# A change to a kernel

A Trainium2 kernel in raw Bass. Each change is traced through the code before it is run; then its result is given, and at the end why.

## The inputs

From the reference program:

~~~python
D_MODEL = 1024
BATCH = 1
SEQ = 256
DEPTH = 2
DEC_BATCH = 8
DEC_SEQ = 1
PAST_LEN = 256
PAGE_SIZE = 128
N_A_LAYERS = DEPTH // 2
N_B_LAYERS = DEPTH - N_A_LAYERS
N_DENSE = (DEPTH + 1) // 2
N_MOE = DEPTH // 2
GLA_HEADS = 4
GLA_KEY_DIM = D_MODEL // 2
GLA_VAL_DIM = D_MODEL
GLA_DK = GLA_KEY_DIM // GLA_HEADS
GLA_DV = GLA_VAL_DIM // GLA_HEADS
GLA_GATE_RANK = 16
GLA_GATE_NORM = 16.0
GLA_CHUNK = 64
GLA_IN_DIM = 2 * GLA_KEY_DIM + 2 * GLA_VAL_DIM + GLA_GATE_RANK
SB_HEADS = 16
SB_HEAD_DIM = D_MODEL // SB_HEADS
SB_QBLOCK = 128
SB_BIAS_INIT = -7.0
D_FF = 2816
N_EXPERTS = 8
TOP_K = 2
D_FF_EXPERT = 3584
EPS = 1e-6
kernel_name = "yoco_gla_stickbreaking_adaln_decoder_step"
~~~

The reference program's inputs, by name, type and shape:

~~~text
x_prompt: float32 [1, 256, 1024]
x_sample: float32 [8, 1, 1024]
cache_k: float32 [20, 128, 16, 64]
cache_v: float32 [20, 128, 16, 64]
state_gla: float32 [1, 8, 4, 128, 256]
page_table: int32 [8, 2]
c_prompt: float32 [1, 1024]
c_sample: float32 [8, 1024]
ada_w: float32 [2, 1024, 6144]
ada_b: float32 [2, 6144]
norm_mix: float32 [2, 1024]
norm_ffn: float32 [2, 1024]
gla_w_in: float32 [1, 1024, 3088]
gla_w_gate2: float32 [1, 16, 512]
gla_b_gate: float32 [1, 512]
gla_norm: float32 [1, 256]
gla_w_out: float32 [1, 1024, 1024]
kv_norm: float32 [1024]
kv_ada_w: float32 [1024, 2048]
kv_ada_b: float32 [2048]
kv_w: float32 [1024, 2048]
sb_w_q: float32 [1, 1024, 1024]
sb_b: float32 [1, 16]
sb_w_out: float32 [1, 1024, 1024]
ffn_w_gate_up: float32 [1, 1024, 5632]
ffn_w_down: float32 [1, 2816, 1024]
moe_w_router: float32 [1, 1024, 8]
moe_b_router: float32 [1, 8]
moe_w_gate_up: float32 [1, 8, 1024, 7168]
moe_w_down: float32 [1, 8, 3584, 1024]
final_norm: float32 [1024]
final_ada_w: float32 [1024, 2048]
final_ada_b: float32 [2048]
~~~

## The kernel

This version passes the check below. Parts that the changes do not touch are left out, as marked.

~~~python
from contextlib import ExitStack
import concourse.bass as bass
from concourse import mybir
ALU = mybir.AluOpType
ACT = mybir.ActivationFunctionType
AX = mybir.AxisListType
F32 = mybir.dt.float32
F32R = mybir.dt.float32r
U32 = mybir.dt.uint32
I32 = mybir.dt.int32
P = 128
D = 1024
# ... lines 13 to 21 left out
GH, DK, DV, C = 4, 128, 256, 64
NCH = TP // C
HALF = C // 2
GR = 16
SH, SD = 16, 64
PAGES = 2
FF, FE, NE = 2816, 3584, 8
FFC, FEC = FF // P, FE // P
DOWN_ROWS = -(-FFC // KC)
EPS = 1e-6
EXP_CAP = 43.0
S0 = 4
RING = 3
UNITS = 4
QUART = 1024
AHEAD = UNITS - 1
CAP = 128
TURN_ROWS_AT, SPLIT_ROWS_AT, GATE_ROWS_AT = 66, 70, 40
TILE = 4096
MIX0, FFN0, MIX1, KV, FFN1, FINAL = range(6)
IN_GLA, IN_GLA_OUT, IN_FFN, IN_Q, IN_KV, IN_SB_OUT = range(6)
IN_OF = {MIX0: IN_GLA, FFN0: IN_FFN, MIX1: IN_Q, KV: IN_KV}
SHORT, SHORT_IN = list(IN_OF), list(IN_OF.values())
LONG_NO = {MIX0: 0, FFN1: 1, FINAL: 2}
ROOT_NO = {MIX0: 0, FFN0: 1, MIX1: 2, FFN1: 3, FINAL: 4}
SHIFT = {MIX0: 0, FFN0: 24, KV: 96, MIX1: 48, FFN1: 72, FINAL: 112}
SCALE = {MIX0: 8, FFN0: 32, KV: 104, MIX1: 56, FFN1: 80, FINAL: 120}
GAIN = {MIX0: 0, FFN0: 16, KV: 32, MIX1: 8, FFN1: 24, FINAL: 40}
# ... lines 50 to 69 stand in the diff
SLOT_AT, BEFORE = [], []
for tile in STREAM:
    SLOT_AT.append(SLOT_AT[TILE_AT[STAYS[tile]]] if tile in STAYS else (SLOT_AT[-1] + 1) % RING if SLOT_AT else 0)
    BEFORE.append(max((n for n, s in enumerate(SLOT_AT[:-1]) if s == SLOT_AT[-1]), default=None))
BASE = SLOT_AT[-1] + 1
LAST_IN = [max(n for n, s in enumerate(SLOT_AT) if s == (BASE + j) % RING) for j in range(RING)]
PER_E = 21
WORK = 13 * 1024 + 96
WORK3 = WORK - 3 * P - SH
SPLIT = [t for t in STREAM if t[0] not in ("k_cache", "v_cache", "ada")]
UNIT_AT = {t: 4 * n for n, t in enumerate(SPLIT)}
LATE = [UNIT_AT[kind, 0] + m for kind in ("gla_in", "gla_out", "sb_out") for m in range(AHEAD)]
NU = 4 * len(SPLIT)
BLOCKS = ([("gla_in", i) for i in range(24)] + [("gla_out", i) for i in range(8)] + [("ffn_up", i) for i in range(44)]
          + [("ffn_down", i) for i in range(8)] + [("sb_q", i) for i in range(8)] + [("kv", i) for i in range(16)]
          + [("sb_out", i) for i in range(8)])
BLOCK_AT = {k: n for n, k in enumerate(BLOCKS)}
BY_ACT = ("gla_in", "kv", "sb_q")
NEVER = -1.0e30
ELSEWHERE = 1000.0
Q_ROWS = 3
# ... lines 91 to 97 stand in the diff
def build(nc, A, O, cap=CAP):
    y_prompt, y_sample, k_prompt, v_prompt, gla_prompt, k_sample, v_sample, gla_sample = O
    ctx = ExitStack()
    with ctx:
        def sb(name, shape, dt=F32):
            return ctx.enter_context(nc.sbuf_tensor(name, shape, dt))
        def sem(name):
            return ctx.enter_context(nc.semaphore(name))
        ring = [sb(f"ring{i}", [P, TILE]) for i in range(RING)]
        x = sb("x", [P, KC, T])
        h = sb("h", [P, KC, T])
        w_hi = [sb(f"w_hi{i}", [P, QUART], F32R) for i in range(UNITS)]
        w_lo = [sb(f"w_lo{i}", [P, QUART], F32R) for i in range(UNITS)]
        mod = sb("mod", [P, P, NC9])
        gain = sb("gain", [P, 6, KC, NC9])
        vec_a = sb("vec_a", [P, P])
        vec_b = sb("vec_b", [P, VEC_B])
        rstd = sb("rstd", [P, T])
        ea = sb("ea", [P, GH, NB])
        top_i = sb("top_i", [P, TT, 8], U32)
        most = sb("most", [P, 1], I32)
        w_router = sb("w_router", [P, KC, NE])
        sb_bias = sb("sb_bias", [P, SH])
        router_bias = sb("router_bias", [P, NE])
        ident = sb("ident", [P, P])
        ones = sb("ones", [P, P])
        neg_after = sb("neg_after", [P, P])
        before = sb("before", [P, P])
# ... lines 126 to 278 left out
        S = {}
# ... lines 280 to 282 left out
        named("consts", "c_zero", "small_loaded", "c_loaded", "x_loaded", "vec_turned", "vec_kept",
              "c_silu", "c_turned", "c_kept",
              "x_turned", "x_kept", "hi_ready", "lo_ready", "unit_used", "ada_done", "ada_copied", "ada_turned",
              "ada_kept", "gains_ready", "squared", "ss_done", "ms_ready", "root_ready", "scaled", "h_ready", "hs_ready",
# ... lines 287 to 323 left out
        for n, (kind, i) in enumerate(STREAM):
            count[SLOT_AT[n]] += 64 if kind in ("k_cache", "v_cache") else 32 if kind == "ffn_up" else 16
            lands.append(count[SLOT_AT[n]])
        LAND0 = list(count)
        def read_out(kind, i):
            if kind == "k_cache":
                return S["z_s_ready"], 2 * i + 2
            if kind == "v_cache":
                return S["opv_done"], STRIPS * (i + 1)
            if kind == "ada":
                return S["ada_done"], STRIPS * (i + 1)
            return S["lo_ready"], UNIT_AT[kind, i] + 4
        def quarter(raw, kind, j, ks=4):
# ... lines 337 to 342 left out
            if kind == "ffn_down":
                return raw[:].rearrange("p (k c) -> p k c", k=KC)[:, 0:ks, j * P:(j + 1) * P]
            return raw[:].rearrange("p (k c) -> p k c", k=KC)[:, :, j * P:(j + 1) * P]
        def unit(v, kind, n, ks=4):
            k, c = {"up": (2, 512), "down": (1, D), "ffn_down": (ks, P)}.get(kind, (KC, P))
            return v[n % UNITS][:, 0:k * c].rearrange("p (k c) -> p k c", k=k)
        def chunks_of(kind, i):
            return min(KC, FFC - KC * (i % DOWN_ROWS)) if kind == "ffn_down" else 4
# ... lines 351 to 375 left out
        def _(eng):
# ... lines 377 to 379 left out
            for n, (kind, i) in enumerate(STREAM):
                dst, landing = ring[SLOT_AT[n]], loaded[SLOT_AT[n]]
                if kind == "ada" and 4 <= i < 4 + NB * PAGES:
# ... lines 383 to 387 left out
                if kind in ("k_cache", "v_cache"):
# ... lines 389 to 394 left out
                if kind == "ada":
# ... lines 396 to 404 left out
                elif kind == "ffn_down":
                    half, r = i // DOWN_ROWS, i % DOWN_ROWS
                    k = chunks_of(kind, i)
                    eng.dma_start(cols8(dst)[:, 0:k, :], rows(A["ffn_w_down"][0], r * D, k, half * 512,
                                                              half * 512 + 512)).then_inc(landing, 16)
                else:
                    w = {"gla_in": A["gla_w_in"][0], "gla_out": A["gla_w_out"][0], "kv": A["kv_w"],
                         "sb_q": A["sb_w_q"][0], "sb_out": A["sb_w_out"][0]}[kind]
# ... lines 413 to 585 left out
        def _(eng):
# ... lines 587 to 601 left out
            def ada_turn(i):
                eng.wait_ge(S["ada_copied"], i + 1)
                for j in range(4):
                    last = eng.transpose(pb[ADA_BANKS[i]][:, j * P:(j + 1) * P], ada_row[:, i % 2, j * P:(j + 1) * P], ident[:])
                last.then_inc(S["ada_turned"], 1)
            def ada_strips(i, half):
                for g in range(STRIPS):
                    k = half * STRIPS + g
                    last = eng.matmul(pb[ADA_BANKS[i]][g * STRIP:(g + 1) * STRIP, :], c_pad[:, k, :],
                                      cols8(slot("ada", i))[:, k, :], start=half == 0, stop=half == 1)
                    if half == 1:
                        last.then_inc(S["ada_done"], 1)
            def ada_whole(i):
                landed(eng, "ada", i)
                ada_strips(i, 0)
                ada_strips(i, 1)
            def ada_behind(m):
                eng.wait_ge(S["ada_kept"], BEHIND_SUMS[m][0])
                for i in BEHIND_SUMS[m]:
                    ada_whole(i)
            def turn_behind(m, i):
                if i < len(BEHIND_SUMS[m]):
                    ada_turn(BEHIND_SUMS[m][i])
            def ada(lo, hi, ends=False):
                for u in range(lo, hi):
                    i, j = u // 4, u % 4
                    if j == 0 and i >= 1 and i in ADA_STARTS:
                        eng.wait_ge(S["ada_kept"], i)
                    elif j == 0 and i >= 2:
                        eng.wait_ge(S["ada_kept"], i - 1)
                    if j == 1:
                        landed(eng, "ada", i)
                    if j % 2 == 1:
                        ada_strips(i, j // 2)
                    if j == 1 and i not in ADA_STARTS:
                        ada_turn(i - 1)
                if ends:
                    ada_turn(hi // 4 - 1)
            eng.wait_ge(S["c_kept"], 1)
            ada(0, 4)
# ... lines 642 to 651 left out
            ada(4, 16, ends=True)
# ... lines 653 to 660 left out
            def project(kind, n_tiles, m, first=0, then=None):
                for i in range(first, n_tiles):
                    for j in range(4):
                        n, u = BLOCK_AT[kind, 4 * i + j], UNIT_AT[kind, i] + j
# ... lines 665 to 720 left out
            def updates(c):
# ... lines 722 to 727 left out
                half = slice(c % 2 * C, c % 2 * C + C)
                for g in range(GH):
                    last = eng.matmul(pb[4 + c % 2 * 2 + g // 2][:, (g % 2) * DV:(g % 2 + 1) * DV],
                                      ktok[half, c // 2, g * DK:(g + 1) * DK], vtok[half, c // 2, g * DV:(g + 1) * DV],
                                      start=True, stop=True)
                last.then_inc(S["u_done"], 1)
            def outputs(t):
                eng.wait_ge(S["state_ready"], 3 + t)
                for g in range(GH):
                    for c in (2 * t, 2 * t + 1):
                        half = slice(c % 2 * C, c % 2 * C + C)
                        last = eng.matmul(pb[4 + 2 * t + g // 2][half, (g % 2) * DV:(g % 2 + 1) * DV], st[half, t * GH + g, :],
                                          vtok[half, t, g * DV:(g + 1) * DV], start=True, stop=c == 0)
                    for c in (2 * t, 2 * t + 1):
                        half = slice(c % 2 * C, c % 2 * C + C)
                        if c > 0:
                            last = eng.matmul(pb[4 + 2 * t + g // 2][half, (g % 2) * DV:(g % 2 + 1) * DV],
# ... lines 745 to 776 left out
            project("gla_in", 6, IN_GLA, first=1, then=lambda i: i in AFTER_IN and AFTER_IN[i][0](*AFTER_IN[i][1:]))
            eng.wait_ge(S["kept_act"], 24)
            ada(16, 20)
            updates(2)
            ada(20, 24)
# ... lines 782 to 784 left out
            ada(24, 28)
            outputs(1)
            outer(1)
            ada(28, 32)
            for b in range(NB):
                outputs_s(b)
                if b + 2 < NB:
                    outer(b + 2)
                if b in (3, 5):
                    turn_o(b // 4)
                if b in BESIDE_STATES:
                    ada(4 * BESIDE_STATES[b], 4 * BESIDE_STATES[b] + 4)
            ada_turn(9)
            eng.wait_ge(S["os_scaled"], 1)
            for a in range(2):
                last = eng.transpose(pb[5][:, a * P:(a + 1) * P], o_s[:, a * P:(a + 1) * P], ident[:])
            last.then_inc(S["os_turned"], 1)
            eng.wait_ge(S["ada_kept"], 10)
            project("gla_out", 2, IN_GLA_OUT)
            sum_squares(FFN0)
            ada_behind(FFN0)
            def behind_up(i):
                turn_behind(FFN0, i)
                if i % 4 == 0 and i // 4 in BESIDE_UP:
                    ada_turn(BESIDE_UP[i // 4])
            for i in range(11):
                if i in BESIDE_UP:
                    eng.wait_ge(S["ada_kept"], BESIDE_UP[i])
                    ada_whole(BESIDE_UP[i])
                project("ffn_up", i + 1, IN_FFN, first=i, then=behind_up)
# ... lines 815 to 821 stand in the diff
                        free_bank(n)
                    wh, wl = unit(w_hi, "ffn_down", u, ks), unit(w_lo, "ffn_down", u, ks)
                    for k in range(ks):
                        f = KC * r + k
                        if half == 0 and j == 0:
                            eng.wait_ge(S["act_ready"], f + 1)
                        last = three(pb[n % 4][:, 0:T], wh[:, k, :], wl[:, k, :], act_hi[:, f, :], act_lo[:, f, :],
                                     f == 0, f == FFC - 1)
                    last.then_inc(S["unit_used"], 1)
            sum_squares(MIX1)
            ada_behind(MIX1)
            project("sb_q", 2, IN_Q, then=lambda i: turn_behind(MIX1, i))
            def turn_kv(i):
                t, q = TURNS[i]
                n = TOK[t]
                eng.wait_ge(S["kept_act"], empt[BLOCK_AT["kv", 4 * q + 3]][1])
                if i >= 2:
                    eng.wait_ge(S["kv_kept"], i - 1)
                for j in range(4):
# ... lines 841 to 854 stand in the diff
                if g >= 2:
                    eng.wait_ge(S["p_exp"], g - 1)
                to = [pb[2 * (g % 2) + a] for a in range(2)]
                heads = [slice(a * SD, (a + 1) * SD) for a in range(2)]
                for a in range(2):
                    eng.matmul(to[a][:, 0:384], sixty_fourth[:], bias_r[:, 2 * g + a:2 * g + a + 1].to_broadcast([P, 384]),
                               start=True, stop=False, skip_group_check=True)
                for a in range(2):
                    eng.matmul(to[a][:, 0:256].rearrange("p (s t) -> p s t", s=2), ident_r[:],
                               never[:].unsqueeze(1).to_broadcast([P, 2, P]), start=False, stop=False, skip_group_check=True)
                for n, (s, t) in enumerate(((0, 0), (1, 1), (0, 1))):
                    for a in range(2):
                        last = eng.matmul(to[a][:, n * P:(n + 1) * P], kvq[heads[a], g, s * P:(s + 1) * P],
                                          kvq[heads[a], 16 + g, t * P:(t + 1) * P], start=False, stop=True,
                                          skip_group_check=True)
                last.then_inc(S["z_done"], 1)
            def later_sums(g):
                eng.wait_ge(S["l_ready"], g + 1)
                lg = l_buf[:, g % 2, :, :]
                for a in range(2):
                    eng.matmul(pb[2 * (g % 2) + a][:, 0:384], neg_after[:], lg[:, a, :], start=False, stop=False,
                               skip_group_check=True)
                for a in range(2):
                    last = eng.matmul(pb[2 * (g % 2) + a][:, 256:384], neg_ones[:], lg[:, a, P:2 * P], start=False, stop=True,
                                      skip_group_check=True)
                last.then_inc(S["rc_done"], 1)
            def values(g):
# ... lines 882 to 891 left out
            def values_s(i):
                landed(eng, "v_cache", i)
# ... lines 894 to 896 left out
                vt = slot("v_cache", i)
# ... lines 898 to 901 left out
                        last = eng.matmul(pb[5][g * STRIP:(g + 1) * STRIP, :], zs[:, page, 2 * i + odd, :], vt[:, lo:lo + 512],
                                          start=page == 0, stop=page == PAGES - 1, skip_group_check=True)
                        if page == PAGES - 1:
                            last.then_inc(S["opv_done"], 1)
            def own_rows(i, done):
                eng.wait_ge(S["own_ready"], i + 1)
                eng.wait_ge(S["hl_ready"], IN_SB_OUT * KC + done)
                for j in range(4):
                    last = eng.matmul(rows_s.rearrange("p (a j) b -> p a j b", a=2)[:, :, j, 2 * i:2 * i + 2],
                                      own_v.rearrange("p h d -> p (h d)")[:, j * P:(j + 1) * P],
                                      sel_own.rearrange("p (a o) -> p a o", a=2), start=True, stop=True, skip_group_check=True)
                last.then_inc(S["os_done_all"], 1)
            eng.wait_ge(S["kept_act"], empt[BLOCK_AT["kv", 15]][1])
            eng.wait_ge(S["att_consts"], 4 + 2 * STRIPS)
            eng.wait_ge(S["bias_ready"], 2)
            G = SH // 2
            z_products(0)
            z_products(1)
            for i in range(9, 12):
                turn_kv(i)
            eng.wait_ge(S["kv_kept"], 12)
            eng.wait_ge(S["qs_kept"], 1)
            for g in range(G + 1):
                if g < G:
                    later_sums(g)
                if g in OWN_DURING and OWN_DURING[g] >= 1:
                    own_rows(OWN_DURING[g] - 1, g - 1)
                if g >= 1:
                    values(g - 1)
                if g in ADA_DURING:
                    ada(4 * ADA_DURING[g], 4 * ADA_DURING[g] + 4, ends=g == G - 1)
                if g + 2 < G:
                    z_products(g + 2)
                if g == 1:
                    eng.wait_ge(S["l_s"], 1)
                    neg = pb[5][:, 0:P].rearrange("p (b h) -> p b h", b=NB), pb[5][:, P:2 * P].rearrange("p (b h) -> p b h", b=NB)
                    eng.matmul(neg[0], neg_after[:], ls[:, 0, :, :], start=True, stop=False, skip_group_check=True)
                    eng.matmul(neg[0], neg_ones[:], ls[:, 1, :, :], start=False, stop=True, skip_group_check=True)
                    eng.matmul(neg[1], neg_after[:], ls[:, 1, :, :], start=True, stop=True, skip_group_check=True).then_inc(S["rcs_done"], 1)
                if g in OWN_DURING:
                    values_s(OWN_DURING[g])
            own_rows(NB // 2 - 1, G)
            eng.wait_ge(S["os_lo"], 1)
            project("sb_out", 2, IN_SB_OUT)
            sum_squares(FFN1)
            eng.wait_ge(S["kept_dve"], empt[-1][1])
            eng.wait_ge(S["ada_kept"], 28)
            ada_whole(28)
            ada_whole(29)
            def turn_h(i):
                t, a = i // 2, i % 2
                if i >= 2:
                    eng.wait_ge(S["h_tok_kept"], i - 1)
                for j in range(4):
                    last = eng.transpose(pb[6 + i % 2][0:TOK[t], j * P:(j + 1) * P], h[:, 4 * a + j, t * P:t * P + TOK[t]], ident[:])
                last.then_inc(S["h_tok_turned"], 1)
            eng.wait_ge(S["hs_ready"], FFN1 + 1)
            for k in range(KC):
                eng.wait_ge(S["h_ready"], LONG_NO[FFN1] * KC + k + 1)
                last = eng.matmul(pb[4][0:NE, 0:T], w_router[:, k, :], h[:, k, :], start=k == 0, stop=k == KC - 1)
            last.then_inc(S["logits_done"], 1)
            ada_turn(28)
            ada_turn(29)
# ... lines 965 to 981 left out
            ada_whole(30)
# ... lines 983 to 989 left out
            ada_whole(31)
            ada_turn(30)
# ... lines 992 to 996 left out
            ada_turn(31)
# ... lines 998 to 1127 left out
        def _(eng):
# ... lines 1129 to 1133 left out
            def split(m, late=False):
                if m >= NU or m in LATE and not late:
                    return
                kind, i = SPLIT[m // 4]
                ks = chunks_of(kind, i)
                if m % 4 == 0:
                    landed(eng, kind, i)
                if m >= UNITS:
                    eng.wait_ge(S["unit_used"], m - UNITS + 1)
                eng.copy(unit(w_hi, kind, m, ks), quarter(slot(kind, i), kind, m % 4, ks)).then_inc(S["hi_ready"], 1)
# ... lines 1144 to 1151 left out
            def ada_copy(i):
                eng.wait_ge(S["ada_done"], STRIPS * (i + 1))
                if i >= 2:
                    eng.wait_ge(S["ada_turned"], i - 1)
                eng.copy(ada_row[:, i % 2, :], pb[ADA_BANKS[i]]).then_inc(S["ada_copied"], 1)
            def first_splits(kind):
                for m in range(AHEAD):
                    split(UNIT_AT[kind, 0] + m, late=True)
            def ada(lo, hi, ends=False):
                for u in range(lo, hi):
                    i, j = u // 4, u % 4
                    if j == 0 and i not in ADA_STARTS:
                        ada_copy(i - 1)
                if ends:
                    ada_copy(hi // 4 - 1)
# ... lines 1167 to 1169 left out
            ada_copy(0)
# ... lines 1171 to 1173 left out
            for i in range(1, 4):
                ada_copy(i)
# ... lines 1176 to 1183 left out
            def norm(m, splits=True, during=(), after=None):
# ... lines 1185 to 1190 left out
                ada(*during or (0, 0))
# ... lines 1192 to 1195 left out
                else:
                    eng.wait_ge(S["unit_used"], UNIT_AT["sb_q", 1] + 4)
                if m in SHORT:
                    eng.wait_ge(S["hs_ready"], m + 1)
                    eng.copy(hh[:, :, TP:T], h[:, :, TP:T]).then_inc(S["hsh_ready"], 1)
                    for k in range(KC):
# ... lines 1202 to 1204 left out
                        if k == 4 and BEHIND_SUMS[m]:
                            ada_copy(BEHIND_SUMS[m][0])
                    for i in BEHIND_SUMS[m][1:]:
                        ada_copy(i)
# ... lines 1209 to 1219 left out
            def block(kind, i):
                u = UNIT_AT[kind, i // 4] + i % 4
                split(u + AHEAD)
                eng.wait_ge(S["unit_used"], u + 1)
                return pb[BLOCK_AT[kind, i] % 4][:, 0:T]
            def split_during(kind, n_tiles, first=0):
                for u in range(4 * first, 4 * n_tiles):
                    split(UNIT_AT[kind, 0] + u + AHEAD)
# ... lines 1228 to 1240 left out
            ends = cum.rearrange("p (u s) t -> p u s t", s=2)[:, :, 1, HALF - 1]
            factors = ((qd, qd), (kd, kd), (qo, qo), (ko, ko),
                       (qe, cum.rearrange("p u t -> p (u t)").rearrange("p (h t) -> p h t", h=GH)),
                       (ke, ke), (dec, ends), (ea[:], la[:, :, TP:T]))
# ... lines 1245 to 1279 left out
            ada(16, 28)
            eng.preload_act_table_set("sqrt_and_others")
            scale_o(0)
            ada(28, 32)
# ... lines 1284 to 1287 left out
            for b in range(NB):
                if b in BESIDE_STATES:
                    ada(4 * BESIDE_STATES[b], 4 * BESIDE_STATES[b] + 4)
                if b in (4, 6):
                    t = b // 6
                    eng.wait_ge(S["o_gated"], 2 * t + 2)
                    eng.copy(by_half(hh, t), by_half(h, t)).then_inc(S["o_hi"], 1)
            ada_copy(9)
            eng.wait_ge(S["os_done"], STRIPS * NB)
            root = ss_o[:, 2 * GH:2 * GH + 1]
            link(eng.activation(o_s, pb[4][:, 0:DV], ACT.Square, accum_out=root))
            eng.activation(root, root, ACT.Sqrt, bias=tiny[:], scale=1.0 / DV).then_inc(S["o_root"], 1)
            eng.wait_ge(S["o_rstd"], 3)
            eng.activation(o_s, pb[4][:, 0:DV], ACT.Copy, scale=root).then_inc(S["os_scaled"], 1)
            eng.wait_ge(S["o_gated"], 6)
            eng.copy(hh[:, :, TP:T], h[:, :, TP:T]).then_inc(S["hh_ready"], KC)
            first_splits("gla_out")
            split_during("gla_out", 2)
            norm(FFN0, after=(S["kept_dve"], empt[BLOCK_AT["gla_out", 7]][1]))
            for i in range(S0):
                eng.wait_ge(S[f"s0_stored{i}"], 16 * len(range(i, NB, S0)))
            eng.wait_ge(S["state_stored"], 16)
            for i in range(FFC + 1):
                if i < FFC:
                    if i % 2 == 0 and i // 2 in BESIDE_UP:
                        ada_copy(BESIDE_UP[i // 2])
                    got = block("ffn_up", 2 * i)
                    if i >= 2:
                        eng.wait_ge(S["kept_dve"], empt[BLOCK_AT["ffn_up", 2 * i - 4]][1])
                    eng.activation(silu_a[:, i % 2, :], got, ACT.Silu).then_inc(S["silu_done"], 1)
                    split(UNIT_AT["ffn_up", i // 2] + i % 2 * 2 + 1 + AHEAD)
# ... lines 1319 to 1325 stand in the diff
                eng.activation(kvq[:, 16 + i, :], block("sb_q", i), ACT.Copy, scale=float(SD) ** -0.5).then_inc(S["kept_act"], 1)
            norm(KV)
            eng.wait_ge(S["qs_turned"], 1)
            eng.copy(qs_tok[:, 0:512], pb[4][0:NB, :])
            eng.copy(qs_tok[:, 512:D], pb[5][0:NB, :]).then_inc(S["qs_kept"], 1)
            def keep_kv(i):
                t, q = TURNS[i]
                eng.wait_ge(S["kv_turned"], i + 1)
                eng.copy(kvtok[0:TOK[t], t, q * 512:(q + 1) * 512], pb[6 + i % 2][0:TOK[t], :]).then_inc(S["kv_kept"], 1)
            for i in range(16):
                eng.copy(kvq[:, i, :], block("kv", i)).then_inc(S["kept_act"], 1)
                if i - 1 in TURN_AFTER:
                    keep_kv(TURN_AFTER[i - 1])
            eng.preload_act_table_set("natural_log_exp_and_others")
            for i in range(8, 12):
                keep_kv(i)
            z_banks = lambda g: psum[:, 2 * (g % 2) * 512:(2 * (g % 2) + 2) * 512].rearrange("p (a c) -> p a c", a=2)[:, :, 0:384]
            def soft(g):
                eng.wait_ge(S["z_done"], g + 1)
                if g >= 2:
                    eng.wait_ge(S["rc_done"], g - 1)
                lg = l_buf[:, g % 2, :, :]
                link(eng.activation(lg, z_banks(g), ACT.Abs))
                link(eng.activation(lg, lg, ACT.Exp, scale=-1.0))
                eng.activation(lg, lg, ACT.Ln, bias=1.0).then_inc(S["soft_ready"], 1)
            G = SH // 2
            soft(0)
            soft(1)
            for g in range(G + 1):
                if g < G:
                    eng.wait_ge(S["rc_done"], g + 1)
                    if g >= 2:
                        eng.wait_ge(S["pv_done"], g - 1)
                    eng.activation(p_buf[:, g % 2, :, :], z_banks(g), ACT.Exp).then_inc(S["p_exp"], 1)
                if g >= 1:
                    eng.wait_ge(S["pv_done"], g)
                    eng.copy(hh[:, g - 1, 0:TP], pb[4][:, 0:TP]).then_inc(S["hh_ready"], 1)
                if g in ADA_DURING:
                    ada(4 * ADA_DURING[g], 4 * ADA_DURING[g] + 4, ends=g == G - 1)
                if g == 1:
                    eng.wait_ge(S["abs_s"], 1)
                    link(eng.activation(ls, ls, ACT.Exp, scale=-1.0))
                    eng.activation(ls, ls, ACT.Ln, bias=1.0).then_inc(S["soft_s"], 1)
                if g == 2:
                    eng.wait_ge(S["args_s"], 1)
                    eng.activation(zs[:, :, :, 0:SH], zs[:, :, :, 0:SH], ACT.Exp).then_inc(S["exps_s"], 1)
                if g + 2 < G:
                    soft(g + 2)
            eng.wait_ge(S["os_done_all"], NB // 2)
            eng.copy(hh[:, :, TP:T], rows_s).then_inc(S["os_hi"], 1)
            first_splits("sb_out")
            split_during("sb_out", 2)
            norm(FFN1, splits=False, after=(S["kept_dve"], empt[-1][1]), during=(112, 120))
            ada_copy(29)
            eng.wait_ge(S["logits_done"], 1)
            eng.copy(lg8[:], pb[4][0:NE, 0:T]).then_inc(S["lg_kept"], 1)
            def keep_h_tok(i):
                t, a = i // 2, i % 2
                eng.wait_ge(S["h_tok_turned"], i + 1)
                eng.copy(h_tok[0:TOK[t], t, a * 512:(a + 1) * 512], pb[6 + i % 2][0:TOK[t], :]).then_inc(S["h_tok_kept"], 1)
            def send_rows(t):
                eng.wait_ge(S["h_tok_kept"], 2 * t + 2)
                eng.dma_start(h_rows[t * P:t * P + TOK[t], :], h_tok[0:TOK[t], t, :]).then_inc(S["h_rows_sent"], 16)
            for i in range(2 * TT):
                keep_h_tok(i)
                if i in (2, 4):
                    send_rows(i // 2 - 1)
            send_rows(2)
            eng.preload_act_table_set("natural_log_exp_and_others")
            ada_copy(30)
            eng.wait_ge(S["gates_exp"], 1)
            eng.activation(e2[:, 0:TT], e2[:, 0:TT], ACT.Exp).then_inc(S["gates_exp_done"], 1)
            ada_copy(31)
# ... lines 1399 to 1477 left out
        def _(eng):
# ... lines 1479 to 1483 left out
            def split(m, late=False):
                if m >= NU or m in LATE and not late:
                    return
                kind, i = SPLIT[m // 4]
                ks = chunks_of(kind, i)
                eng.wait_ge(S["hi_ready"], m + 1)
                eng.tensor_tensor(unit(w_lo, kind, m, ks), quarter(slot(kind, i), kind, m % 4, ks),
                                  unit(w_hi, kind, m, ks), ALU.subtract).then_inc(S["lo_ready"], 1)
            def first_splits(kind):
                for m in range(AHEAD):
                    split(UNIT_AT[kind, 0] + m, late=True)
# ... lines 1495 to 1498 left out
            def ada_add(i):
                o = ADA_ORDER[i]
                eng.wait_ge(S["ada_turned"], i + 1)
                to, got = mod[:, 4 * o:4 * o + 4, :], pb[ADA_BANKS[i]].rearrange("p (k g c) -> p k c g", k=4, c=STRIP)
                link(eng.tensor_reduce(to, got[:, :, 0:NC9, :], AX.X, ALU.add))
                eng.tensor_tensor(to, to, vec_a[:, 4 * o:4 * o + 4].unsqueeze(2).to_broadcast([P, 4, NC9]),
                                  ALU.add).then_inc(S["ada_kept"], 1)
            def ada(lo, hi, ends=False):
                for u in range(lo, hi):
                    i, j = u // 4, u % 4
                    if j == 3 and i not in ADA_STARTS:
                        ada_add(i - 1)
                if ends:
                    ada_add(hi // 4 - 1)
            ada(0, 4)
# ... lines 1514 to 1521 left out
            ada_add(0)
            hs_in = h[:, :, TP:T]
            eng.tensor_tensor(hs_in, x[:, :, TP:T], rstd[:, TP:T].unsqueeze(1).to_broadcast([P, KC, NB]), ALU.mult)
            for k in range(KC):
                if k in (2, 6):
                    ada_add(1 + k // 4)
                eng.tensor_tensor(x_scaled[:, k, 0:TP], x[:, k, 0:TP], rstd[:, 0:TP], ALU.mult).then_inc(S["scaled"], 1)
            ada_add(3)
            eng.wait_ge(S["ada_kept"], ADA_NEEDED[MIX0])
# ... lines 1531 to 1550 left out
            def norm(m):
                eng.wait_ge(S["ada_kept"], ADA_NEEDED[m])
# ... lines 1553 to 1561 left out
                else:
                    eng.wait_ge(S["unit_used"], UNIT_AT["sb_q", 1] + 4)
# ... lines 1564 to 1584 left out
            def split_during(kind, n_tiles, first=0):
                for u in range(4 * first, 4 * n_tiles):
                    split(UNIT_AT[kind, 0] + u + AHEAD)
# ... lines 1588 to 1593 left out
            def add_block(kind, i, gate):
                n = BLOCK_AT[kind, i]
                tile = i // 4 * DOWN_ROWS + DOWN_ROWS - 1 if kind == "ffn_down" else i // 4
                u = UNIT_AT[kind, tile] + i % 4
                split(u + AHEAD)
# ... lines 1599 to 1603 left out
            split_during("gla_in", 2)
            eng.wait_ge(S["log_sig"], 1)
            link(eng.scalar_tensor_tensor(la, la, 0.0, t_abs, ALU.min, ALU.subtract))
            u_in = UNIT_AT["gla_in", 2] + AHEAD
            split(u_in)
# ... lines 1609 to 1613 left out
            split(u_in + 1)
# ... lines 1615 to 1621 left out
            split(u_in + 2)
# ... lines 1623 to 1626 left out
            split(u_in + 3)
            split(u_in + 4)
# ... lines 1629 to 1633 left out
            for n, (v, w) in enumerate(((by_head(qd), q), (by_head(kd), k), (by_chunk(qo), side(q, 1)),
# ... lines 1635 to 1637 left out
                split(u_in + 5 + n)
            split(u_in + 11)
            split(u_in + 12)
# ... lines 1641 to 1693 left out
            ada(16, 20)
            next_state(2)
            ada(20, 24)
# ... lines 1697 to 1699 left out
            ada(24, 28)
            roots(1, GH, 2 * GH)
            update_s(1)
            ada(28, 32)
            for b in range(NB):
# ... lines 1705 to 1708 left out
                if b in BESIDE_STATES:
                    ada(4 * BESIDE_STATES[b], 4 * BESIDE_STATES[b] + 4)
                if b in (5, 7):
                    low_o(b // 6)
            ada_add(9)
# ... lines 1714 to 1721 left out
            eng.tensor_tensor(hl[:, :, TP:T], h[:, :, TP:T], hh[:, :, TP:T], ALU.subtract).then_inc(S["hl_ready"], KC)
            first_splits("gla_out")
            for i in range(8):
                add_block("gla_out", i, GATE[MIX0])
            norm(FFN0)
            for i in range(S0):
                eng.wait_ge(S[f"s0_stored{i}"], 16 * len(range(i, NB, S0)))
            eng.wait_ge(S["state_stored"], 16)
            for i in range(FFC + 1):
                if i < FFC:
                    n, u = BLOCK_AT["ffn_up", 2 * i + 1], UNIT_AT["ffn_up", i // 2] + i % 2 * 2
                    if i == 1:
                        ada_add(10)
                        ada_add(11)
                    if i % 2 == 1 and i // 2 in BESIDE_UP:
                        ada_add(BESIDE_UP[i // 2])
                    split(u + AHEAD)
                    split(u + 1 + AHEAD)
                    eng.wait_ge(S["unit_used"], u + 2)
                    eng.wait_ge(S["silu_done"], i + 1)
                    if i >= 2:
                        eng.wait_ge(S["act_ready"], i - 1)
                    eng.tensor_tensor(act32[:, i % 2, :], silu_a[:, i % 2, :], pb[n % 4][:, 0:T], ALU.mult).then_inc(S["kept_dve"], 1)
                if i >= 1:
                    eng.wait_ge(S["act_hi_ready"], i)
                    eng.tensor_tensor(act_lo[:, i - 1, :], act32[:, (i - 1) % 2, :], act_hi[:, i - 1, :],
# ... lines 1748 to 1754 stand in the diff
            link(eng.memset(zs, 0.0))
            eng.wait_ge(S["att_consts"], 4 + 2 * STRIPS)
            eng.tensor_copy(bias_r[:], sb_bias[:]).then_inc(S["bias_ready"], 1)
# ... lines 1758 to 1765 stand in the diff
            page_of = lambda b, page: slot("k_cache", b // 2)[:, (b % 2 * 2 + page) * D:(b % 2 * 2 + page + 1) * D]
            def page0_scores(b):
                if b % 2 == 0:
                    landed(eng, "k_cache", b // 2)
                eng.wait_ge(S[f"q_row{b % Q_ROWS}_loaded"], 16 * (b // Q_ROWS + 1))
                eng.tensor_tensor(page_of(b, 0), page_of(b, 0), q_rows[b % Q_ROWS], ALU.mult).then_inc(S["prod0_ready"], 1)
                eng.wait_ge(S["prod0_ready"], b + 1)
                eng.tensor_reduce(zs[:, 0, b, 0:SH], by_head(page_of(b, 0)), AX.X, ALU.add)
            def page1_scores(b):
                eng.wait_ge(S["prod1_ready"], b + 1)
                eng.tensor_reduce(zs[:, 1, b, 0:SH], by_head(page_of(b, 1)), AX.X, ALU.add).then_inc(S["z_s_ready"], 1)
            for u in range(16):
                if u in PAGES_DURING:
                    page, b = PAGES_DURING[u]
                    (page1_scores if page else page0_scores)(b)
                split(UNIT_AT["kv", 0] + u + AHEAD)
            for page, b in PAGES_AFTER:
                (page1_scores if page else page0_scores)(b)
            G = SH // 2
            z_banks = lambda g: psum[:, 2 * (g % 2) * 512:(2 * (g % 2) + 2) * 512].rearrange("p (a c) -> p a c", a=2)[:, :, 0:384]
            def softplus(g):
                eng.wait_ge(S["soft_ready"], g + 1)
                lg = l_buf[:, g % 2, :, :]
                eng.scalar_tensor_tensor(lg, z_banks(g), 0.0, lg, ALU.max, ALU.add).then_inc(S["l_ready"], 1)
            z_of_s = zs[:, :, :, 0:SH]
            as_rows = lambda v: v.rearrange("p a b h -> p (a b) h")
            softplus(0)
            def own_values(i):
                eng.wait_ge(S["opv_done"], STRIPS * (i + 1))
                if i >= 1:
                    eng.wait_ge(S["os_done_all"], i)
                eng.tensor_tensor(own_v, pb[5].rearrange("p (h d) -> p h d", h=8),
                                  own.unsqueeze(2).to_broadcast([P, 8, SD]), ALU.mult).then_inc(S["own_ready"], 1)
            for g in range(G + 1):
                if g + 1 < G:
                    softplus(g + 1)
                if g >= 1:
                    eng.wait_ge(S["hh_ready"], IN_SB_OUT * KC + g)
                    eng.tensor_tensor(hl[:, g - 1, 0:TP], pb[4][:, 0:TP],
                                      hh[:, g - 1, 0:TP], ALU.subtract).then_inc(S["hl_ready"], 1)
                if g in ADA_DURING:
                    ada(4 * ADA_DURING[g], 4 * ADA_DURING[g] + 4, ends=g == G - 1)
                if g == 0:
                    eng.wait_ge(S["z_s_ready"], NB)
                    link(eng.tensor_tensor(as_rows(z_of_s), as_rows(z_of_s), sb_bias[:].unsqueeze(1).to_broadcast([P, PAGES * NB, SH]),
                                           ALU.add))
                    eng.scalar_tensor_tensor(as_rows(ls), as_rows(z_of_s), -1.0, as_rows(z_of_s), ALU.mult, ALU.max).then_inc(S["abs_s"], 1)
                if g == 1:
                    eng.wait_ge(S["soft_s"], 1)
                    eng.scalar_tensor_tensor(as_rows(ls), as_rows(z_of_s), 0.0, as_rows(ls), ALU.max, ALU.add).then_inc(S["l_s"], 1)
                if g == 2:
                    eng.wait_ge(S["rcs_done"], 1)
                    eng.tensor_tensor(as_rows(z_of_s), as_rows(z_of_s), pb[5][:, 0:256].rearrange("p (r h) -> p r h", h=SH),
                                      ALU.add).then_inc(S["args_s"], 1)
                if g in OWN_DURING:
                    own_values(OWN_DURING[g])
            eng.wait_ge(S["os_hi"], 1)
            eng.tensor_tensor(hl[:, :, TP:T], rows_s, hh[:, :, TP:T], ALU.subtract).then_inc(S["os_lo"], 1)
            first_splits("sb_out")
            for i in range(8):
                add_block("sb_out", i, GATE[MIX1])
            norm(FFN1)
            eng.wait_ge(S["kv_stored"], 16 * 6)
            eng.memset(slot_m[:], 0.0)
            eng.tensor_scalar(slot_no[:], iota[:, 0:CAP], -ELSEWHERE, None, ALU.add)
            eng.tensor_copy(token_r[:], token_no[:].unsqueeze(2).to_broadcast([P, TT, 2]))
            link(eng.memset(logit[:], 0.0))
            eng.wait_ge(S["lg_turned"], 1)
            for t in range(TT):
                n = TOK[t]
                last = eng.tensor_tensor(logit[0:n, t, :], pb[5][0:n, t * NE:(t + 1) * NE], router_bias[0:n, :], ALU.add)
            link(last)
# ... lines 1838 to 1850 left out
            ada_add(28)
            ada_add(29)
# ... lines 1853 to 1876 left out
            ada_add(30)
            ada_add(31)
            busiest = eng.value_load(most[0:1, 0:1], min_val=0, max_val=T)
            with eng.If(busiest <= cap):
# ... lines 1881 to 1883 left out
                eng.wait_ge(S["ada_kept"], ADA_NEEDED[FINAL])
# ... lines 1885 to 2003 left out
~~~

## The check

Each version is built for the chip and then run in the instruction-level simulator with its race detector on. The run must end, and the outputs must be finite and agree with the reference within bounds. A version can fail by a data race, a semaphore race, a deadlock, NaN or inf, wrong values, a read of memory that it has not written, or a refusal by the build. The simulator fills memory that was never written with NaN and refuses most reads of bytes that still belong to an earlier tile. The race detector takes semaphore waits and drains, with what follows from them, as order. Queue order serves between TensorE's matmuls and transposes, except in the row-tile case below; on another engine it does not order a compute instruction's write after an earlier compute instruction's read, whatever the distance. It also counts as data races, when nothing orders them, two engines on one PSUM bank and 32-partition quadrant, reads included; two matmuls from different row tiles of one tiling mode into one bank and quadrant; and two Pool instructions in which different Q7 cores both read or both write the same 16 partitions, the cores being counted from each operand's start partition. A wait on an engine's compute instruction covers its earlier compute instructions. Most reads of SBUF or PSUM bytes last written under another tensor's name are refused, padding included.

## Change 1, to the kernel above

~~~diff
--- before.py
+++ after.py
@@ -50,20 +50,21 @@
 GATE = {MIX0: 16, FFN0: 40, MIX1: 64, FFN1: 88}
 GLA_GAIN, GLA_BIAS, VEC_B = 48, 50, 54
 ADA_ORDER = [*range(16), *range(24, 28), *range(16, 24), *range(28, 32)]
-ADA_GROUPS = ((0, (0, 1)), (4, (2, 3)), (10, (4, 5)), (22, (6, 7)), (28, (2, 3)), (30, (0, 1)))
+ADA_GROUPS = ((0, (0, 1)), (4, (2, 3)), (10, (4, 5)), (26, (6, 7)), (28, (2, 3)), (30, (0, 1)))
 BESIDE_STATES = {1: 8, 3: 9}
-BEHIND_SUMS = {FFN0: (10, 11), MIX1: (20, 21), KV: ()}
+BEHIND_SUMS = {FFN0: (10, 11), MIX1: (24, 25), KV: ()}
 BESIDE_UP = {2: 12, 3: 13, 4: 14, 5: 15, 6: 16, 7: 17, 8: 18, 9: 19}
+BESIDE_DOWN = {0: 20, 1: 21, 3: 22, 4: 23}
 ADA_STARTS = [start for start, _ in ADA_GROUPS]
 ADA_BANKS = [[banks for start, banks in ADA_GROUPS if start <= i][-1][i % 2] for i in range(len(ADA_ORDER))]
 ADA_NEEDED = {MIX0: 4, FFN0: 10, MIX1: 16, KV: 20, FFN1: 26, FINAL: 32}
 STREAM = ([("ada", i) for i in range(4)] + [("gla_in", i) for i in range(6)] + [("ada", i) for i in range(4, 10)]
           + [("gla_out", i) for i in range(2)] + [("ffn_up", 0), ("ada", 10), ("ada", 11)]
           + [t for i in range(1, 11) for t in ([("ada", BESIDE_UP[i])] if i in BESIDE_UP else []) + [("ffn_up", i)]]
-          + [("ffn_down", i) for i in range(6)]
-          + [("sb_q", 0), ("ada", 20), ("ada", 21), ("sb_q", 1)]
+          + [t for i in range(6) for t in ([("ada", BESIDE_DOWN[i])] if i in BESIDE_DOWN else []) + [("ffn_down", i)]]
+          + [("sb_q", 0), ("ada", 24), ("ada", 25), ("sb_q", 1)]
           + [("kv", 0), ("kv", 1), ("k_cache", 0), ("kv", 2), ("k_cache", 1), ("kv", 3), ("k_cache", 2), ("k_cache", 3)]
-          + [("ada", 22)] + [t for i in range(4) for t in (("ada", 23 + i), ("v_cache", i))] + [("ada", 27)]
+          + [("v_cache", 0), ("ada", 26), ("v_cache", 1), ("v_cache", 2), ("ada", 27), ("v_cache", 3)]
           + [("sb_out", i) for i in range(2)] + [("ada", i) for i in range(28, 32)])
 TILE_AT = {k: n for n, k in enumerate(STREAM)}
 STAYS = {("k_cache", 1): ("k_cache", 0), ("kv", 3): ("kv", 1)}
@@ -91,7 +92,7 @@
 PAGES_DURING = {1: (0, 0), 2: (0, 1), 3: (1, 0), 4: (1, 1), 7: (0, 2), 8: (0, 3), 9: (1, 2), 10: (1, 3), 13: (0, 4),
                 14: (0, 5), 15: (1, 4)}
 PAGES_AFTER = ((1, 5), (0, 6), (0, 7), (1, 6), (1, 7))
-ADA_DURING = {0: 22, 1: 23, 3: 24, 4: 25, 6: 26, 7: 27}
+ADA_DURING = {3: 26, 6: 27}
 OWN_DURING = {2: 0, 3: 1, 5: 2, 6: 3}
 TURNS = [(t, q) for q in range(4) for t in range(TT)]
 TURN_AFTER = {5: 0, 6: 1, 7: 2, 9: 3, 10: 4, 11: 5, 13: 6, 14: 7, 15: 8}
@@ -815,7 +816,12 @@
             for i in range(2 * DOWN_ROWS):
                 half, r = i // DOWN_ROWS, i % DOWN_ROWS
                 ks = chunks_of("ffn_down", i)
+                if i in BESIDE_DOWN:
+                    eng.wait_ge(S["ada_kept"], BESIDE_DOWN[i])
+                    ada_whole(BESIDE_DOWN[i])
                 for j in range(4):
+                    if j == 1 and i in BESIDE_DOWN:
+                        ada_turn(BESIDE_DOWN[i])
                     n, u = BLOCK_AT["ffn_down", 4 * half + j], UNIT_AT["ffn_down", i] + j
                     has_unit(u)
                     if r == 0:
@@ -841,14 +847,14 @@
                     last = eng.transpose(pb[6 + i % 2][0:n, j * P:(j + 1) * P], kvq[:, 4 * q + j, t * P:t * P + n], ident[:])
                 last.then_inc(S["kv_turned"], 1)
             eng.wait_ge(S["kept_act"], empt[BLOCK_AT["sb_q", 7]][1])
-            eng.wait_ge(S["ada_kept"], 22)
+            eng.wait_ge(S["ada_kept"], 26)
             for j in range(8):
                 last = eng.transpose(pb[4 + j // 4][0:NB, (j % 4) * P:(j % 4 + 1) * P], kvq[:, 16 + j, TP:T], ident[:])
             last.then_inc(S["qs_turned"], 1)
             def behind_kv(i):
                 if i in TURN_AFTER:
                     if TURN_AFTER[i] == 0:
-                        eng.wait_ge(S["ada_kept"], 22)
+                        eng.wait_ge(S["ada_kept"], 26)
                     turn_kv(TURN_AFTER[i])
             project("kv", 4, IN_KV, then=behind_kv)
             def z_products(g):
@@ -1319,7 +1325,11 @@
                 if i >= 1:
                     eng.wait_ge(S["kept_dve"], empt[BLOCK_AT["ffn_up", 2 * i - 2]][1])
                     eng.copy(act_hi[:, i - 1, :], act32[:, (i - 1) % 2, :]).then_inc(S["act_hi_ready"], 1)
-            split_during("ffn_down", 6)
+            for i in range(6):
+                for j in range(4):
+                    split(UNIT_AT["ffn_down", i] + j + AHEAD)
+                    if j == 0 and i in BESIDE_DOWN:
+                        ada_copy(BESIDE_DOWN[i])
             norm(MIX1, after=(S["kept_dve"], empt[BLOCK_AT["ffn_down", 7]][1]))
             eng.wait_ge(S["att_consts"], 4 + 2 * STRIPS)
             for i in range(8):
@@ -1748,7 +1758,11 @@
                                       ALU.subtract).then_inc(S["act_ready"], 1)
             eng.wait_ge(S["ada_kept"], 12)
             for half in range(2):
-                split_during("ffn_down", DOWN_ROWS * half + DOWN_ROWS - 1, first=DOWN_ROWS * half)
+                for i in range(DOWN_ROWS * half, DOWN_ROWS * half + DOWN_ROWS - 1):
+                    for j in range(4):
+                        split(UNIT_AT["ffn_down", i] + j + AHEAD)
+                        if j == 1 and i in BESIDE_DOWN:
+                            ada_add(BESIDE_DOWN[i])
                 for j in range(4):
                     add_block("ffn_down", 4 * half + j, GATE[FFN0])
             norm(MIX1)
@@ -1758,8 +1772,8 @@
             eng.wait_ge(S["bias_ready"], 1)
             eng.tensor_tensor(bias_r[SD:P, :], sb_bias[SD:P, :], bias_r[SD:P, :], ALU.subtract).then_inc(S["bias_ready"], 1)
             split_during("sb_q", 1)
-            ada_add(20)
-            ada_add(21)
+            ada_add(24)
+            ada_add(25)
             split_during("sb_q", 2, first=1)
             norm(KV)
             by_head = lambda v: v.rearrange("p (h d) -> p h d", h=SH)
~~~

### Trace

1. Hunks in diff order.
 - Constants: ADA_GROUPS moves start 22 to 26, so tiles 22 to 25 use banks 4/5 and only 26, 27 use 6/7. BEHIND_SUMS[MIX1] becomes (24, 25). BESIDE_DOWN = {0: 20, 1: 21, 3: 22, 4: 23} is new. STREAM is reordered, touching ring slots.
 - ADA_DURING becomes {3: 26, 6: 27}.
 - TensorE ffn_down loop: a wait on `ada_kept`, `ada_whole`, and `ada_turn` at j == 1.
 - TensorE kv part: the two waits of 22 become 26.
 - ScalarE ffn_down: loop written out, with `ada_copy` after j == 0.
 - VectorE ffn_down: loop written out, with `ada_add` at j == 1.
 - VectorE sb_q: `ada_add(24)`, `ada_add(25)` replace 20, 21.

2. Banks. For starts 10 to 25, `banks[i % 2]` gives 20→4, 21→5, 22→4, 23→5, 24→4, 25→5. The ffn_down products go to `pb[n % 4]`, banks 0 to 3. Does tile 20 overwrite bank 4 while tile 18 is still being reduced? TensorE runs `eng.wait_ge(S["ada_kept"], BESIDE_DOWN[i])`, value 20, so tiles 0 to 19 are all added. The strips stop with `ada_done`, the copy waits `STRIPS * (i + 1)`, the turn waits `ada_copied` i+1 and the add waits `ada_turned` i+1. Bank 4 thus passes between engines under semaphores, as the Trainium skill's PSUM page demands per bank and quadrant. Closed.

3. Does the ffn_down interleave lock up? Let U be the first unit of tile 0.
 - TensorE: kept ≥ 20, strips of 20, unit U, then `ada_turn(20)`, which needs `ada_copied` 21.
 - ScalarE: `split(U+3)` needs `unit_used` ≥ U and a tile already landed, then `ada_copy(20)` needs the strips and the turn of 18, which kept ≥ 20 already implies. No dependence on unit U+1.
 - VectorE: `split(U+3)`, `split(U+4)`, `ada_add(20)`. The hi half of U+4 needs `unit_used` ≥ U+1 (unit U is done before the turn) and ffn_down 1 landed.
 - Tile 1: TensorE waits kept ≥ 21, met by `ada_add(20)`.
 - Tile 2: no ada. VectorE runs `range(0, 2)` and then four `add_block`s. Tile 3 waits kept ≥ 22, met by `ada_add(21)` at i = 1.
 - Tile 4, the last one with ada: kept ≥ 23, met by `ada_add(22)` at i = 3. Keys 0, 1, 3, 4 all lie in VectorE's ranges (0, 1 and 3, 4).
 No cycle.

4. Ring slots through ffn_down, naming the slot of ada 20 as a: ada20 a, fd0 b, ada21 c, fd1 a, fd2 b, ada22 c, fd3 a, ada23 b, fd4 c, fd5 a, sb_q0 b, ada24 c, ada25 a, sb_q1 b. Does fd1 wait on something later than its use? It needs ada20's strips, issued at the start of tile 0. fd4 needs ada22's strips, issued at the start of tile 3, and its first split is ScalarE's i = 3, j = 1. sb_q0 needs ada23's strips, at tile 4. Closed.

5. Behind the MIX1 sums: `ada_behind(MIX1)` waits kept ≥ 24, met by `ada_add(23)`. ScalarE copies 24 at k == 4 and 25 after; turns run in the sb_q `then`; VectorE adds 24 and 25 around sb_q. The query transposes into banks 4 and 5 now wait kept ≥ 26, which is after 25. The internals of `sum_squares` are left out.

6. Slots through attention: kv0 c, kv1 a, k0 b, kv2 c, k1 b (stays), kv3 a (stays), k2 b, k3 c, v0 a, ada26 b, v1 c, v2 a, ada27 b, v3 c, sb_out0 a, sb_out1 b, 28 c. TensorE uses v0 at g = 2, 26 then v1 at g = 3, v2 at g = 5, 27 then v3 at g = 6, the stream order. ada26 needs k2's scores; ada27 needs ada26's strips from g = 3. Loading does not block.

7. The ada calls inside the attention loop. TensorE:
 `ada(4 * ADA_DURING[g], 4 * ADA_DURING[g] + 4, ends=g == G - 1)` with `G = SH // 2` = 8, so `ends` holds only for g = 7.
 - g = 3: `ada(104, 108)`. i = 26 is in ADA_STARTS: wait kept ≥ 26 (met), strips, no turn.
 - g = 6: `ada(108, 112)`. i = 27: wait kept ≥ 26, first strips at j = 1, then `ada_turn(26)`, remaining strips at j = 3. `ends` is 6 == 7, false.
 - g = 7: 7 is no longer a key, so there is no call.
 The g = 6 exchange itself moves: ScalarE's `ada_copy(26)` comes after pv_done 6, which `values(5)` gave before.
 Who then turns tile 27? In the old dictionary 7: 27 made `ends` true and ran `ada_turn(hi // 4 - 1)` = `ada_turn(27)`. Now no call does.

8. The same for the other engines. ScalarE at g = 6 runs `ada_copy(26)`; its `ada_copy(27)` came from the same `ends` condition and is gone. The later `during=(112, 120)` gives i = 28, a start, so no copy of 27, and i = 29, giving `ada_copy(28)`. VectorE at g = 6 runs `ada_add(26)`; `ada_add(27)` is gone as well. The next VectorE adds printed are 28 and 29.

9. What depends on tile 27? `ada_kept` stands at 27 after tiles 0 to 26. VectorE's FFN1 norm needs ADA_NEEDED[FFN1] = 26, which passes. TensorE, after sb_out and `sum_squares(FFN1)`, runs `eng.wait_ge(S["ada_kept"], 28)` before `ada_whole(28)`. The 28th increment could come only from `ada_add(28)`, which waits `ada_turned` ≥ 29. `ada_turned` stands at 27, and the next turns printed are `ada_turn(28)` and `ada_turn(29)`, on TensorE beyond the blocked wait. ScalarE's `ada_copy(28)` waits for `ada_done` STRIPS * 29, also beyond it. No engine can move the count: TensorE stays there on every schedule. Could a left-out line turn tile 27? In the version that passes, `ends` already does it once and the counts agree (28 adds before the wait of 28), so an extra one would break those counts.

10. Weighing. The relocation of tiles 20 to 25 is consistent in banks, ring slots and counts. The fault is that `ends=g == G - 1` no longer meets the last entry of ADA_DURING, which moved from g = 7 to g = 6. Copy, turn and add of tile 27 vanish together, and TensorE's wait for `ada_kept` 28 is never met. Nothing printed earlier shows a race or an illegal operand. The forecast is a hang at the start of the FFN1 part, certain on every schedule.

Verdict before the run: it deadlocks (chance of passing: 2 in 100).

### Result

The version deadlocked.

~~~text
DeadlockException: Deadlock detected!
simulate(): machine quiescent with 17 timeline(s) still parked — deadlock:
  core 0 I-10485: parked on SemWait { wait: SyncWait { sync_type: semaphore, id: 123, ant_name: Some("root_ready"), wait_mode: sem_ge_imm, wait_value: Some(4), wait_reg: None }, receive_overhead_ns: 7 }
  core 0 I-501: parked on SemWait { wait: SyncWait { sync_type: semaphore, id: 115, ant_name: Some("ada_done"), wait_mode: sem_ge_imm, wait_value: Some(116), wait_reg: None }, receive_overhead_ns: 0 }
  core 0 I-5604: parked on SemWait { wait: SyncWait { sync_type: semaphore, id: 118, ant_name: Some("ada_kept"), wait_mode: sem_ge_imm, wait_value: Some(28), wait_reg: None }, receive_overhead_ns: 12 }
[cut]
~~~

## Trying a fix

Steps 7 to 9 found it: `ada_kept` 28 is TensorE's wait before `ada_whole(28)`; `ada_done` 116, `STRIPS * 29`, is `ada_copy(28)`; `root_ready` 4 likely follows. The message is cut. All three engines need `ends` at the last `ADA_DURING` key; `max(ADA_DURING)` preserves g = 6.

~~~diff
--- before.py
+++ after.py
@@ -936,5 +936,5 @@
                     values(g - 1)
                 if g in ADA_DURING:
-                    ada(4 * ADA_DURING[g], 4 * ADA_DURING[g] + 4, ends=g == G - 1)
+                    ada(4 * ADA_DURING[g], 4 * ADA_DURING[g] + 4, ends=g == max(ADA_DURING))
                 if g + 2 < G:
                     z_products(g + 2)
@@ -1372,5 +1372,5 @@
                     eng.copy(hh[:, g - 1, 0:TP], pb[4][:, 0:TP]).then_inc(S["hh_ready"], 1)
                 if g in ADA_DURING:
-                    ada(4 * ADA_DURING[g], 4 * ADA_DURING[g] + 4, ends=g == G - 1)
+                    ada(4 * ADA_DURING[g], 4 * ADA_DURING[g] + 4, ends=g == max(ADA_DURING))
                 if g == 1:
                     eng.wait_ge(S["abs_s"], 1)
@@ -1819,5 +1819,5 @@
                                       hh[:, g - 1, 0:TP], ALU.subtract).then_inc(S["hl_ready"], 1)
                 if g in ADA_DURING:
-                    ada(4 * ADA_DURING[g], 4 * ADA_DURING[g] + 4, ends=g == G - 1)
+                    ada(4 * ADA_DURING[g], 4 * ADA_DURING[g] + 4, ends=g == max(ADA_DURING))
                 if g == 0:
                     eng.wait_ge(S["z_s_ready"], NB)
~~~

At g = 6 ScalarE copies tiles 26 and 27, TensorE turns both and VectorE adds both, so `ada_kept` reaches 28. The new wait for the copy of 27 stands before `values_s(3)`, but that copy needs only strips already issued and the turn of 25, and the add precedes `own_values(3)`, so no cycle forms. What remains is a fault in the left-out lines that the hang hid; a pass is likely. Chance of passing: 88 in 100.

The patched version passed the check.

The pass confirms that the three `ends` edits together cure the hang, and the diff leaves the change's tables as they are; no edit was tested alone, and the chip was not tried. TensorE now waits for tile 27's copy before `values_s(3)`.

"is `ada_copy(28)`" says too much: `read_out("ada", 28)` gives the same count. The `root_ready` reading rests on left-out lines.

## Why change 1 failed

The rule comes from the code: a semaphore wait is never met when the only increments that could reach its count lie behind that same wait.

Before the change, the last key of `ADA_DURING` was 7, which equals `G - 1`; that coincidence alone let the loop bound stand for the last tile. A chip would hang as well (not run).

The trace in hindsight. Steps 7 and 9 decided it, and both hold: `ends` is false at g = 6, and `ada_kept` stays at 27 before the wait for 28.

The pass shows that the ffn_down interleave and bank moves of steps 2 to 5 hold in the simulator, since the patched version leaves those lines alone.

Step 5 left `sum_squares` open for left-out lines, and step 9 inferred from the passing counts that no left-out line turns tile 27; the deadlock agrees. The trace named no second fault, and the run of the patched version showed none.

To carry over. When a change moves or removes the last entry of a schedule table, check every flag that recognises the last trip by a loop bound, such as `g == G - 1`. Then count the closing increments against the next wait.
